# A change to a kernel

A Trainium2 kernel in raw Bass. Each change is traced through the code before it is run; then its result is given, and at the end why.

## The inputs

From the reference program:

~~~python
D_MODEL = 1024
BATCH = 1
SEQ = 512
DEPTH = 2
CHUNK = 64
Q_BLOCK = 128
HEAD_DIM = 64
N_HEADS_TOTAL = D_MODEL // HEAD_DIM
N_HEADS_B = N_HEADS_TOTAL // 4
N_HEADS_A = (N_HEADS_TOTAL - N_HEADS_B) // 2
N_HEADS_C = N_HEADS_TOTAL - N_HEADS_A - N_HEADS_B
DIFF_QK_DIM = HEAD_DIM // 2
DIFF_V_DIM = HEAD_DIM
WIDTH_A = N_HEADS_A * HEAD_DIM
WIDTH_B = N_HEADS_B * DIFF_V_DIM
WIDTH_C = N_HEADS_C * HEAD_DIM
B_QK_WIDTH = N_HEADS_B * 2 * DIFF_QK_DIM
D_MIX = WIDTH_A + WIDTH_B + WIDTH_C
IN_COLS = 3 * WIDTH_A + 2 * B_QK_WIDTH + WIDTH_B + 3 * WIDTH_C
LEFT_CHUNKS = 8
BAND = (LEFT_CHUNKS + 1) * CHUNK
REL_CLIP = 128
D_FF = 2816
NORM_EPS = 1e-6
NEG_INF = -1e30
FFN_RESIDUAL_WEIGHT = 0.5
N_META = 16
GROUP_HEAD_DIM = 64
D_MIX_2 = D_MODEL
ATTN_HEADS = 8
ATTN_HEAD_DIM = 64
D_ATTN = ATTN_HEADS * ATTN_HEAD_DIM
D_CONV = D_MIX_2 // 4
D_SC = D_MIX_2 - D_ATTN - D_CONV
CONV_KERNEL = 31
SC_KERNEL = 3
FFN_KERNEL = 3
RMS_EPS = 1e-6
LN_EPS = 1e-5
D_IN = sum(IN_SPLITS)
def setup_inputs(seed=0):
    out = dict(first_inputs(seed))
    for name, value in second_inputs(seed + 1).items():
        if name != "x":
            out[name + "_2"] = value
    return out
def setup_inputs(seed=0):
    import zlib
    import numpy as np
    out = dict(_drawn_inputs(seed))
    spreads = {}
    factors = {'diff_lambda_q1': 2.984,
     'diff_lambda_k1': 7.104,
     'a_dw_b_2': 4.28,
     'a_ln_g_2': 2.871,
     'a_ln_b_2': 8.0}
    for name, (base, spread) in spreads.items():
        noise = np.random.default_rng([zlib.crc32(name.encode()), seed]).standard_normal(out[name].shape)
        drawn = base * np.exp(spread * noise) if base else spread * noise
        out[name] = __import__('jax').numpy.asarray(drawn.astype(out[name].dtype))
    for name, factor in factors.items():
        out[name] = (out[name] * factor).astype(out[name].dtype)
    return out
~~~

## The kernel

This version passes the check below. Parts that the changes do not touch are left out, as marked.

~~~python
import math
from contextlib import ExitStack
import concourse.bass as bass
from concourse import mybir
F32 = mybir.dt.float32
F32R = mybir.dt.float32r
ALU = mybir.AluOpType
ACT = mybir.ActivationFunctionType
AX = mybir.AxisListType
P = 128
D = 1024
KD = D // P
FF = 2816
KF = FF // P
SEQ = 512
# ... lines 16 to 20 left out
UP_ITERS = FF // PAIR
# ... lines 22 to 72 left out
class Step:
    def __init__(self):
        self.vt = self.sc = None
        self.extra = None
        self.tiles, self.tr = [], []
        self.pairs, self.done = [], []
class Stack:
    def __init__(self, n, s, T, off, nh, TW, NT, GL, evf_layer, conv):
        self.n, self.s = n, s
        self.T, self.off = T, off
        self.nh, self.w = nh, T // nh
        self.TW, self.NT = TW, NT
        self.GL = GL
        self.evf_layer = evf_layer
        self.conv = conv
class Ffn:
    def __init__(self, gb, gb2, ev, hb, gate, up, upoff, down):
        self.gb, self.gb2, self.ev, self.hb = gb, gb2, ev, hb
        self.gate, self.up, self.upoff, self.down = gate, up, upoff, down
LAG1 = 2
OUT_FILL = [3, 2, 2, 2, 2, 1]
OUT_TILES = [(24, t) for t in range(8)] + [(25, t) for t in range(4)]
B_NORM = 24
T_ORDER = (0, 2, 1, 3)
FIRST, LAST = 2, UP_ITERS - 1
ROUNDS = LAST - FIRST
# ... lines 99 to 106 stand in the diff
    for s, st in enumerate(steps):
        st.pv = []
        if s < n:
            st.sc = s
            if s % 4 == 1:
                st.vt = s // 4
        if LAG1 <= s < n + LAG1:
            st.tr = [s - LAG1]
        if s > LAG1:
            st.pv = [s - LAG1 - 1]
            if st.pv[0] % 4 == 3:
                st.pairs = [st.pv[0] // 4]
    for p in range(7):
        tiles = [(3 * p + 3 + j, t) for j in range(3) for t in range(8)]
        for i in range(4):
            n = ([0, 8, 14, 19, 24] if p == 0 else [0, 6, 12, 18, 24])[i:i + 2]
            steps[4 * p + i].tiles = tiles[n[0]:n[1]]
    tiles = OUT_TILES
    for i, k in enumerate(OUT_FILL):
        steps[28 + i].tiles, tiles = tiles[:k], tiles[k:]
    for st in steps:
        st.parts = [st.tiles[0:2], st.tiles[2:4], st.tiles[4:]]
        st.done_in = [[g for g, t in part if t == 7] for part in st.parts]
        st.done = [g for part in st.done_in for g in part]
# ... lines 131 to 134 left out
    for st in steps:
# ... lines 136 to 143 left out
TEV1 = t_events1(STEPS1)
# ... lines 145 to 159 left out
def schedule2():
    steps = [Step() for s in range(UNITS2 + 3)]
    items = [("h", g, hf, t) for g in range(8, PW2) for hf in range(2) for t in range(8)]
    for s, st in enumerate(steps):
        st.sc = s if s < UNITS2 else None
        st.tr = s - 2 if 2 <= s < UNITS2 + 2 else None
        st.pv = s - 3 if s >= 3 else None
        st.vt = s // QB if s % QB == 1 and s < UNITS2 else None
        st.sums = SUMS_STEP.get(s, (None, None, None))
# ... lines 169 to 171 left out
        st.parts = [tiles[:a], tiles[a:c], tiles[c:]]
        st.pw = False
# ... lines 174 to 181 left out
    for st in steps:
        parts = [i for part in st.parts for i in part]
        st.halves = [(i[1], i[2]) for i in parts if i[0] == "h" and i[3] == 7]
        st.done = [g for g, hf in st.halves if hf == 1] + ([PW2] if ("w", 1, 1) in parts else [])
# ... lines 186 to 188 left out
    for st in steps:
# ... lines 190 to 197 left out
    return sum(k is not None for st in STEPS2[:step] for k in st.sums)
# ... lines 199 to 230 left out
def program(nc, I, out):
    with ExitStack() as ctx:
# ... lines 233 to 248 left out
        SS = sb("S", [P, 6, TM + META])
        S = [SS[:, i, :] for i in range(6)]
# ... lines 251 to 269 left out
        ps = ctx.enter_context(nc.psum_tensor("ps", [P, 8, 512], F32))
# ... lines 271 to 285 left out
        m1 = Record()
        m1.ohi = ab("m1_ohi", [P, KD, SEQ], F32R)
        m1.olo = ab("m1_olo", [P, KD, SEQ], F32R)
        m1.q = [ab(f"m1_q{i}", [P, SEQ]) for i in range(2)]
        m1.k = [ab(f"m1_k{i}", [P, SEQ]) for i in range(2)]
        m1.vt = [ab(f"m1_vt{i}", [P, SEQ]) for i in range(2)]
        m1.v = [ab(f"m1_v{i}", [P, 4, P]) for i in range(2)]
        m1.w = [ab(f"m1_w{i}", [P, 4, SEQ]) for i in range(3)]
        m1.scan = ab("m1_scan", [P, 2, SEQ + 1])
        m1.pt = [ab(f"m1_pt{i}", [P, 2, 4, P]) for i in range(2)]
        m1.slope = ab("m1_slope", [P, 4, P], F32R)
        m1.nmax = [ab(f"m1_nmax{i}", [P, 4]) for i in range(3)]
        m1.sums = [ab(f"m1_sums{i}", [P, 4]) for i in range(3)]
        m1.inv = [ab(f"m1_inv{i}", [P, 4]) for i in range(3)]
        m1.c1 = [ab(f"m1_c1{i}", [P, 2]) for i in range(3)]
        m1.nlam = ab("m1_nlam", [P, 1])
        tb = y[:, :, :].rearrange("p k t -> p (k t)")[:, 0:6 * SEQ].rearrange("p (h c) -> p h c", h=6)
        m1.ob, m1.sqb, m1.rb = tb[:, 0:2, :], tb[:, 2:4, :], tb[:, 4:6, :]
# ... lines 304 to 375 left out
        def semaphores(b):
# ... lines 377 to 385 left out
            s.hidden_hi = sem(f"{b}_hidden_hi")
            s.hidden_lo = sem(f"{b}_hidden_lo")
# ... lines 388 to 500 left out
        def split_hi(act, b, g, g2, slot, n=1024, into=None):
# ... lines 502 to 505 left out
            act.activation(into[:, 0:n], raw[slot][:, 0:n], ACT.Copy).then_inc(b.s.weights_hi, 1)
# ... lines 507 to 567 left out
        def pe_pre_sum(pe, g, h):
            c0, w = xcols(g, h)
# ... lines 570 to 572 left out
            if KIND[g][1] == "1":
                pe.matmul(ps[:, sum_bank(g, f"pre {h}"), 0:w], ones[:, 0:P], y[:, 0, c0:c0 + w],
                          start=True, stop=True).then_inc(e.norm_sums, 1)
                return
            for i in range(2):
                ins = pe.matmul(spare(g, h)[:, i, :], ones[:, 0:P], y[:, 0, c0 + i * (w // 2):c0 + (i + 1) * (w // 2)],
                                start=True, stop=True)
            ins.then_inc(e.norm_sums, 1)
        def pe_first(pe, b, g, gb, tiles):
            def view(bank, h, apart=False):
                t0, w = IN[g][h]
                return ps[:, bank, t0:t0 + w] if b.nh == 1 and not apart else ps[:, bank + h, 0:w]
# ... lines 585 to 624 left out
        def act_norm(act, idx, bank, dst, bias=None):
# ... lines 626 to 636 left out
        def act_pre_norm(act, g, h):
            t0, w = IN[g][h]
            act_norm(act, pre(g, h), sum_bank(g, f"pre {h}") if KIND[g][1] == "1" else spare(g, h), r[:, t0:t0 + w])
            if KIND[g] == "F1":
                act.activation(ye[:, t0:t0 + w], ps[:, sum_bank(g, f"pre {h}"), 0:w], ACT.Copy,
                               bias=EPS * EPS * D / P, scale=EPS / P).then_inc(e.eps_made, 1)
        def act_x_hi(act, g, col, h, p):
            t0, w = IN[g][h]
            c0, _ = xcols(g, h)
            act.wait_ge(e.x_new, 8 * g + 4 * h + p + 1)
            for c in (2 * p, 2 * p + 1):
                ins = act.activation(xhi[:, c, t0:t0 + w], x[:, c, c0:c0 + w], ACT.Copy, scale=gain(col, LAYER[g], c))
            ins.then_inc(e.x_hi, 1)
        def act_x_square(act, g, h, p):
            c0, w = xcols(g, h)
            act.activation(y[:, 2 * p:2 * p + 2, c0:c0 + w], x[:, 2 * p:2 * p + 2, c0:c0 + w],
                           ACT.Square).then_inc(e.x_squared, 1)
        def dve_x_lo(dve, g, col, h, p):
            t0, w = IN[g][h]
            c0, _ = xcols(g, h)
            dve.wait_ge(e.x_hi, 8 * g + 4 * h + p + 1)
            for c in (2 * p, 2 * p + 1):
                ins = dve.scalar_tensor_tensor(out=xlo[:, c, t0:t0 + w], in0=x[:, c, c0:c0 + w],
# ... lines 660 to 663 left out
        def dve_x_sum(dve, g, h, ch):
            c0, w = xcols(g, h)
            dve.wait_ge(e.x_squared, 8 * g + 4 * h + 4)
            for n in (4, 2):
                a = y[:, 0:n, c0:c0 + w]
                ch(dve.tensor_tensor(a, a, y[:, n:2 * n, c0:c0 + w], ALU.add))
                ch.wait()
            dve.tensor_tensor(y[:, 0, c0:c0 + w], y[:, 0, c0:c0 + w], y[:, 1, c0:c0 + w],
# ... lines 672 to 696 left out
        def act_yevac(act, b, g, m, post_col):
# ... lines 698 to 704 left out
            for o in range(2):
                c = 2 * m + o
                ins = act.activation(tview(b, y[:, c, OFF[g]:OFF[g] + b.T]), pview(b, obank(g, m, o)), ACT.Copy,
                                     scale=gain(post_col, LAYER[g], c))
            ins.then_inc(e.out_free, 1)
        def act_ypart(act, b, g, gb, nq, m, h, post_col):
# ... lines 711 to 724 left out
            for o in range(2):
                c = 2 * m + o
                ins = act.activation(y[:, c, y0:y0 + w], ps[:, b0 + o * step, 0:w], ACT.Copy,
# ... lines 728 to 737 left out
        def dve_edge(dve, g, ch, factor, nxt, third=None):
            dve_y_add(dve, g, 0)
            for h in range(2):
                t0, w = OUT[g][h]
                c0, _ = ycols(g, h)
# ... lines 743 to 746 left out
                def scaled(p):
                    ch(dve.scalar_tensor_tensor(out=t2(p), in0=y[:, 2 * p:2 * p + 2, c0:c0 + w], scalar=factor,
# ... lines 749 to 751 left out
                for p in range(4):
                    x2 = x[:, 2 * p:2 * p + 2, c0:c0 + w]
# ... lines 754 to 801 left out
        def pe_up_granule(pe, b, l, f, i, q, between=None):
# ... lines 803 to 807 left out
            apart = isinstance(i, int) and i == 0 and not b.conv
            for o in range(2):
                if o == 1 and between is not None:
                    between()
                for kk in range(4):
                    k = 4 * (q % 2) + kk
                    bank, wcol = 4 * (q // 2) + 2 * o, kk * PAIR + o * P
                    if apart:
# ... lines 816 to 911 left out
        def pe_ffn(pe, b, g, f):
# ... lines 913 to 930 left out
            pe_out(pe, b, g, f.gb(l) + UP_GRAN, DOWN_Q, hhi, hlo,
                   lambda k: pe.wait_ge(b.s.hidden_lo, f.hb(l) + k + 1),
                   lambda: pe.wait_ge(b.s.hidden_free, f.ev(l) + 2 * UP_ITERS + CR))
        def act_ffn(act, b, g, f):
            l = LAYER[g]
            gb = f.gb(l)
            def hi_split(i, q):
                split_hi(act, b, gb + 4 * i + q, f.gb2(l) + 2 * i + q // 2, q % 2)
            def first_tap(i, up):
                for o in range(2):
                    act.wait_ge(b.s.up_in, 2 * f.hb(l) + 4 * i + 2 * up + o + 1)
                    act.activation(S[2 + 2 * up + o][:, 0:b.T], S[o][:, 2:2 + b.T], ACT.Copy,
                                   scale=tap(l, 2, 2 * i + o, up)).then_inc(b.s.last_tap, 1)
            n = f.hb(l) // KF
            def sums_hi(count, q):
                act.wait_ge(b.s.sums_made, STRASSEN_GRAN * n + count)
                act.activation(sumhi[q % 2][:, :], wsum[:, :], ACT.Copy).then_inc(b.s.sums_hi, 1)
            def hidden_hi(k):
                act.wait_ge(b.s.hidden_done, f.hb(l) + k + 1)
                act.activation(hhi[:, k, 0:b.T], hf[:, k, 0:b.T], ACT.Copy,
                               scale=-1.0 if k >= 2 * FIRST and k % 2 == 0 else 1.0).then_inc(b.s.hidden_hi, 1)
            def blocks_hi(i, q, count):
                act.wait_ge(b.s.weights_landed[q % 2], 16 * (f.gb2(l) + 2 * i + q // 2) + 16)
                act.wait_ge(b.s.granules_done, gb + 4 * i + q + 1)
                act.activation(blocks(whi[q % 2]), blocks(raw[q % 2]), ACT.Copy).then_inc(b.s.weights_hi, 1)
                sums_hi(count, q)
            def corner(i):
                act.wait_ge(b.s.granules_done, gb + 4 * i + 4 + CR)
                act.wait_ge(b.s.hidden_free, f.ev(l) + 2 * i + 1 + CR)
                act.activation(S[0][:, SEQ // 2:SEQ], ps[:, 4, 0:SEQ // 2], ACT.Copy).then_inc(b.s.corner_out, 1)
            def x_scaled():
                for c in range(KD):
                    ins = act.activation(xg[:, c, :], x[:, c, OFF[g]:OFF[g] + SEQ], ACT.Copy,
                                         scale=gain(PRE[KIND_AT[g]], l, c))
                ins.then_inc(b.s.x_scaled, 1)
            def t_hi(*cs):
                for c in cs:
                    j = T_ORDER[c]
                    act.wait_ge(b.s.t_made, 4 * n + c + 1)
                    act.activation(thi[:, j, :, :], tsum[:, j, :, :], ACT.Copy).then_inc(b.s.t_hi, 1)
# ... lines 971 to 976 left out
            def hidden(i):
                if b.conv:
                    first_tap(i, 1)
                hi_split(i + 1, 2)
                for o in range(2):
                    act.wait_ge(b.s.hidden_done, f.hb(l) + 2 * i + o + 1)
                    act.activation(hhi[:, bass.ds(2 * i + o, 1), 0:b.T].rearrange("p a t -> p (a t)"),
                                   S[4 + o][:, 0:b.T], ACT.Copy).then_inc(b.s.hidden_hi, 1)
            hi_split(0, 3)
# ... lines 986 to 992 left out
            hi_split(1, 1)
# ... lines 994 to 996 left out
            if b.conv:
                with act.Fori(1, UP_ITERS) as i:
                    hi_split(i, 3)
                    silu(i)
                    hi_split(i + 1, 0)
                    hi_split(i + 1, 1)
                    hidden(i)
            else:
                hi_split(1, 3)
                silu(1)
                t_hi(0, 1)
                hi_split(2, 0)
                t_hi(2, 3)
                hi_split(2, 1)
                if g == 0:
                    act_constants(act)
                blocks_hi(FIRST, 2, 1)
                with act.Fori(0, ROUNDS) as j:
                    i = FIRST + j
                    blocks_hi(i, 3, 2 * j + 2)
                    silu(i)
                    hi_split(i + 1, 0)
                    corner(i)
# ... lines 1020 to 1029 stand in the diff
                    hidden_hi(k)
                hi_split(LAST + 1, 2)
                for k in range(16, KF):
                    hidden_hi(k)
                if g == 0:
                    act.wait_ge(s_revd, 16)
                    b0 = rev_dram[0:1, P - 1:P]
                    src = bass.AP(tensor=b0.tensor, offset=b0.offset, ap=[[640, 12], [-1, P], [1, SEQ]])
                    act.dma_start(tbias_dram, src).then_inc(s_tbias, 16)
            act_out(act, b, g, gb + UP_GRAN, f.gb2(l) + UP_GRAN // 2, DOWN_Q, 3)
        def out_hi(act, b, g, gb, gb2, qs, j):
            nq, late = len(qs), LATE[g][0]
            m, q = divmod(j, nq)
            into = home(g, m, q)[0]
            n = qs[q] * PAIR
            if m not in LATE[g] and not (KIND[g] == "M2" and m == 1):
                split_hi(act, b, gb + j, gb2 + j // 2, j % 2, n)
                return
            if KIND[g][0] == "F":
                act.wait_ge(b.s.granules_done, gb + nq * late + {0: -1, 1: 0, 2: 1, 3: 1, 4: 2, 5: 2}[q] + CR)
            elif m == 1:
                act.wait_ge(b.s.granules_done, gb - (1 - q) + CR)
            elif m == late and q == 0:
                act.wait_ge(b.s.pv_done, (LAYER[g] + 1) * (UNITS1 if b.n == 1 else UNITS2))
            split_hi(act, b, gb + j, gb2 + j // 2, j % 2, n, into)
        def act_out(act, b, g, gb, gb2, qs, first=2):
# ... lines 1056 to 1058 left out
            def hi_split(j):
                out_hi(act, b, g, gb, gb2, qs, j)
# ... lines 1061 to 1065 left out
            for j in range(nq * late):
                if j == nq:
                    act.preload_act_table_set("natural_log_exp_and_others")
                if first <= j + 2 < nq * late + 2 * (KIND[g][0] == "F"):
                    hi_split(j + 2)
                if j == 0 and KIND[g] == "M2":
                    for i in range(nq * late, nq * late + 2):
                        hi_split(i)
                if j == nq * late - 1 and KIND[g][0] == "M":
                    for i in range(nq * late + (2 if KIND[g] == "M2" else 0), nq * DOWN_PAIRS):
                        hi_split(i)
# ... lines 1077 to 1081 left out
            if KIND[g][0] == "F":
                for i in range(nq * late + 2, nq * DOWN_PAIRS):
                    hi_split(i)
# ... lines 1085 to 1125 left out
        def dve_ffn(dve, b, g, f, ch):
# ... lines 1127 to 1167 left out
            def hidden_lo(k):
                dve.wait_ge(b.s.hidden_hi, f.hb(l) + k + 1)
                if k >= 2 * FIRST and k % 2 == 0:
                    ins = dve.scalar_tensor_tensor(out=hlo[:, k, 0:b.T], in0=hf[:, k, 0:b.T], scalar=-1.0,
                                                   in1=hhi[:, k, 0:b.T].bitcast(F32), op0=ALU.mult, op1=ALU.subtract)
                else:
                    ins = dve.tensor_tensor(hlo[:, k, 0:b.T], hf[:, k, 0:b.T], hhi[:, k, 0:b.T].bitcast(F32),
                                            ALU.subtract)
                ins.then_inc(b.s.hidden_lo, 1)
# ... lines 1177 to 1252 left out
            def own_lo(i):
                for o in range(2):
                    dve.wait_ge(b.s.hidden_hi, f.hb(l) + 2 * i + o + 1)
                    h = bass.ds(2 * i + o, 1)
                    dve.tensor_tensor(hlo[:, h, 0:b.T].rearrange("p a t -> p (a t)"), S[4 + o][:, 0:b.T],
                                      hhi[:, h, 0:b.T].rearrange("p a t -> p (a t)").bitcast(F32),
                                      ALU.subtract).then_inc(b.s.hidden_lo, 1)
# ... lines 1260 to 1294 left out
            gate(1)
            t_sums()
            lo_split(2, 0)
            t_lo()
            lo_split(2, 1)
            plain_up(1)
            sums_split(FIRST, 2, 1)
            if g == 0:
                dve_constants(dve, ch)
            per = 2 * 2 + 4
            with dve.Fori(0, ROUNDS) as j:
                base, n0 = ch.base, ch.n
                ch.base = base + j * per
                i = FIRST + j
                sums_split(i, 3, 2 * j + 2)
                dve.wait_ge(b.s.hidden_done, f.hb(l) + 2 * i)
                gate(i)
                lo_split(i + 1, 0)
                lo_split(i + 1, 1)
                up(i, j + 1)
                sums_split(i + 1, 2, 2 * j + 3)
                hidden(i)
                assert ch.n == n0 + per, ch.n - n0
            ch.base, ch.n = base, n0 + per * ROUNDS
# ... lines 1319 to 1327 stand in the diff
            for k in range(BESIDE_LAST, 11):
                hidden_lo(k)
            lo_split(LAST + 1, 2)
            for k in range(11, 18):
                hidden_lo(k)
            lo_split(LAST + 1, 3)
            for k in range(18, KF):
                hidden_lo(k)
            dve_out(dve, b, g, gb + UP_GRAN, DOWN_Q, ch, 4)
        def dve_out(dve, b, g, gb, qs, ch, first=2):
            nq = len(qs)
            for j in range(first, DOWN_PAIRS * nq):
                hi, lo = home(g, *divmod(j, nq))
                split_lo(dve, b, gb + j, j % 2, qs[j % nq] * PAIR, handover=(qs is OUT_Q and j == 2), hi=hi, lo=lo)
            if KIND[g][1] == "1" and g + 1 < NSTAGES and KIND[g + 1][1] == "2":
                dve.wait_ge(b1.s.weights_split, LAYERS * b1.GL + CR)
                dve.sem_inc(b2.s.weights_split, CR)
            factor = 0.5 if KIND[g] == "F1" else 1.0
            if g + 1 == NSTAGES:
                dve_edge(dve, g, ch, factor, None)
                return
            for j in range(2 if KIND[g][0] == "F" else 3):
                first_lo(dve, g + 1, j)
            dve_edge(dve, g, ch, factor, PRE[KIND_AT[g + 1]],
                     (lambda: first_lo(dve, g + 1, 2)) if KIND[g][0] == "F" else None)
        def act_first(act):
# ... lines 1354 to 1363 left out
            act.activation(whi[2][:, :], raw2[:, :], ACT.Copy).then_inc(b1.s.weights_hi, 1)
# ... lines 1365 to 1388 left out
                for j in range(3):
                    g = 3 * p + j
                    src = win1[bass.ds(l * D, D), QKV1[p][j]:QKV1[p][j] + P]
                    load_raw(sp, b, mgb(l) + g, g % 2, src, (8, P))
                if p == 1:
                    sp.wait_ge(e.norm_sums, pre(3 * l + 1, 1))
                    sp.wait_ge(s_tbias, 16)
                    for h in (0, 2, 4):
                        sp.dma_start(tb[:, h:h + 2, :],
                                     tbias_dram[l * 6 + h:l * 6 + h + 2, :, :].rearrange("h p c -> p h c")).then_inc(
                                         s_tb[h // 2], 16)
            sp_wout(sp, b, l, mgb(l) + 24, wout1)
        def sp_wout(sp, b, l, gb, W):
            for m in range(DOWN_PAIRS):
                for q in range(2):
                    src = W[bass.ds(l * D + q * 512, 512), m * PAIR:(m + 1) * PAIR]
                    load_raw(sp, b, gb + 2 * m + q, q, src, (4, PAIR))
        def gbank1(g):
            return g if g < 4 else g % 2
        def sbank(u, h, m):
            return 4 + 2 * h + m if KINDS[u // 4] == "B" else 4 + 2 * (u % 2) + h
        def unit1(u):
            p, j = divmod(u, 4)
            return p, j, KINDS[p], P * (j + 1)
# ... lines 1413 to 1419 stand in the diff
            U = l * UNITS1
            TE = l * len(TEV1)
            def gtile(g, t):
                if t == 0:
                    pe.wait_ge(s.weights_split, mgb(l) + g + 1 + CR)
                    if g > 3:
                        pe.wait_ge(s.columns_out, l * 24 + g + 1)
                ins = tile_mm(pe, b, gbank1(g), g % 2, t * P, xhi[:, t, :], xlo[:, t, :], t == 0, t == 7)
                if t == 7:
                    ins.then_inc(s.granules_done, 1)
            def otile(g, t):
                q = g - 24
                o, kk = (t // 4, t % 4) if q == 0 else (t % 2, t // 2)
                if t == 0:
                    pe.wait_ge(s.weights_split, mgb(l) + g + 1 + CR)
                if q == 0 and kk == 0:
                    pe.wait_ge(s.columns_out, l * 24 + 23 + o + CR)
                k = 4 * q + kk
                if o == 0 or q == 0:
                    pe.wait_ge(s.o_hi_out, l * 8 + k + 2)
                    pe.wait_ge(s.o_lo_out, l * 8 + k + 2)
                    if KINDS[k] == "B":
                        pe.wait_ge(s.b_lo, l + 1)
                ins = tile_mm(pe, b, obank(sub, 0, o), g % 2, kk * PAIR + o * P, m1.ohi[:, k, :], m1.olo[:, k, :],
# ... lines 1444 to 1449 left out
            def scores(u):
# ... lines 1451 to 1453 left out
                if u >= 3 and apart(u - 3):
                    pe.wait_ge(s.transposed_out, TE + TEV1["p", u - 3, 1] + 2)
                maps = 2 if kind == "B" else 1
                rows = 64 // maps
                for h in range(2):
                    for m in range(maps):
                        a = 64 * h + rows * m
                        ins = pe.matmul(ps[:, sbank(u, h, m), 0:n], m1.q[p % 2][a:a + rows, P * j:P * j + P],
                                        m1.k[p % 2][a:a + rows, 0:n], start=True, stop=(maps == 1))
                if kind == "B":
                    pe.wait_ge(s.slopes, l + 1)
                    for h in range(2):
                        for m in range(2):
                            ins = pe.matmul(ps[:, sbank(u, h, m), 0:n], m1.slope[:, 2 * (p - 3) + h, :],
                                            distr[:, SEQ - n:SEQ], start=False, stop=True)
                ins.then_inc(s.scores_done, 1)
            def vtrans(p):
                e = TEV1["v", p]
                pe.wait_ge(s.columns_out, l * 24 + 3 * p + 3 + CR)
                pe.wait_ge(s.transposed_out, TE + e + 1)
                for t in range(4):
                    ins = pe.transpose(ps[:, 2, P * t:P * t + P], m1.vt[p % 2][:, P * t:P * t + P], ident[:, :])
                ins.then_inc(s.transposed, 1)
            def ptrans(u, h):
# ... lines 1478 to 1489 stand in the diff
                p, j, kind, n = unit1(u)
                pe.wait_ge(s.transposed_out, TE + TEV1["p", u, 1] + 2)
                if u == 0:
                    pe.wait_ge(s.columns_out, l * 24 + 4 + CR)
                if j == 0:
                    pe.wait_ge(s.o_hi_out, l * 8 + p + 1)
                    pe.wait_ge(s.o_lo_out, l * 8 + p + 1)
                for t in range(j + 1):
                    for h in range(2):
                        ins = pe.matmul(ps[64 * h:64 * h + 64, 3, P * j:P * j + P],
                                        m1.v[p % 2][:, t, 64 * h:64 * h + 64], m1.pt[u % 2][:, h, t, :],
                                        start=(t == 0), stop=(t == j))
                ins.then_inc(s.pv_done, 1)
            def norm_sums(c):
                pe.wait_ge(s.b_act_steps, l * 2 + 1)
                pe.wait_ge(s.transposed_out, TE + TEV1["x", c] + 1)
                ins = pe.matmul(ps[:, 2, :], bd[:, :], m1.sqb[:, c, :], start=True, stop=True)
                ins.then_inc(s.transposed, 1)
            if l == 0:
                pe_constants(pe)
            pe_first(pe, b, sub, mgb(l), [[(gbank1(g), t * P, t, t == 0, t == 7) for t in range(8)] for g in range(3)])
            for st in STEPS1:
                for u in st.tr:
                    ptrans(u, 0)
                    if apart(u):
                        ptrans(u, 1)
                for u in st.pv:
                    if u % 4:
                        pv(u)
# ... lines 1519 to 1526 left out
                for u in st.tr:
                    if not apart(u):
# ... lines 1529 to 1531 left out
                for u in st.pv:
                    if u % 4 == 0:
                        pv(u)
# ... lines 1535 to 1540 left out
                if st.extra is not None:
                    norm_sums(1)
            for t in range(4, 8):
                otile(25, t)
            pe_out(pe, b, sub, mgb(l) + 24, OUT_Q, m1.ohi, m1.olo, begun=1)
        def act_mix1(act, l):
            b, s = b1, b1.s
            sub = l * 3 + 1
            U = l * UNITS1
            TE = l * len(TEV1)
            def hi_split(g):
                split_hi(act, b, mgb(l) + g, mgb2(l) + g // 2, g % 2)
            hi_split(3)
            split_hi(act, b, mgb(l) + 4, mgb2(l) + 2, 0, into=whi[0])
            act_pre_norm(act, sub, 0)
            act_pre_norm(act, sub, 1)
            def outputs(p_):
                act.wait_ge(s.pv_done, U + 4 * p_ + 4)
                if KINDS[p_] == "B":
                    act.activation(m1.ob[:, p_ - 3, :], ps[:, 3, :], ACT.Copy).then_inc(s.o_hi_out, 1)
                    if p_ == 4:
                        act.wait_ge(s.o_hi_out, l * 8 + p_ + 2)
                        act.activation(m1.sqb[:, :, :], m1.ob[:, :, :], ACT.Square).then_inc(s.b_act_steps, 1)
                else:
                    act.activation(m1.ohi[:, p_, :], ps[:, 3, :], ACT.Copy).then_inc(s.o_hi_out, 1)
            def transposed(v, h):
                nn = unit1(v)[3]
                act.wait_ge(s.transposed, TE + TEV1["p", v, h] + 1)
# ... lines 1569 to 1575 stand in the diff
                    act.wait_ge(s.max_done, l * MAX1 + u + 1)
                    for i in range(2):
                        w = m1.w[u % 3][:, i, 0:n]
                        ins = act.activation(w, w, ACT.Exp, bias=m1.nmax[u % 3][:, i:i + 1],
                                             accum_out=m1.sums[u % 3][:, i:i + 1])
                    ins.then_inc(s.exp_done, 1)
                    return
                act.wait_ge(s.transposed, TE + TEV1["p", u - 3, 1] + 1)
                for h in range(2):
                    act.wait_ge(s.max_done, l * MAX1 + 12 + 2 * (u - 12) + h + 1)
                    for m in range(2):
                        ins = act.activation(m1.w[u % 3][:, 2 * m + h, 0:n], ps[:, sbank(u, h, m), 0:n], ACT.Exp,
                                             bias=m1.nmax[u % 3][:, 2 * h + m:2 * h + m + 1],
                                             accum_out=m1.sums[u % 3][:, 2 * m + h:2 * m + h + 1])
                ins.then_inc(s.exp_done, 1)
                act.wait_ge(s.exp_done, U + u + 1)
                act.sem_inc(s.scores_free, 1)
            def sigmoids(u):
                p, j, kind, n = unit1(u)
                w = m1.w[u % 3]
                act.wait_ge(s.scores_done, U + u + 1)
                act.wait_ge(s.transposed, TE + TEV1["p", u - 3, 1] + 1)
                S_ = ps[:, sbank(u, 0, 0):sbank(u, 0, 0) + 2, 0:n]
                act.activation(w[:, 0:2, 0:n], S_, ACT.Sigmoid)
                act.activation(w[:, 2:4, 0:n], S_, ACT.Sigmoid, scale=-1.0).then_inc(s.exp_done, 1)
                act.wait_ge(s.exp_done, U + u + 1)
                act.sem_inc(s.scores_free, 1)
            for h in range(4):
                ins = act.activation(m1.slope[:, h, :], ident[:, :], ACT.Copy, scale=-SLOPE[h])
            ins.then_inc(s.slopes, 1)
            for n_step, st in enumerate(STEPS1):
                for v in st.tr:
# ... lines 1608 to 1613 stand in the diff
                if st.sc is not None and KINDS[st.sc // 4] == "C":
                    sigmoids(st.sc)
                for v in st.tr:
                    if not apart(v):
# ... lines 1618 to 1625 stand in the diff
                if st.vt is not None:
                    act.wait_ge(s.transposed, TE + TEV1["v", st.vt] + 1)
                    act.activation(m1.v[st.vt % 2][:, :, :].rearrange("p a b -> p (a b)"), ps[:, 2, :],
                                   ACT.Copy).then_inc(s.transposed_out, 1)
                for g in st.done_in[2]:
                    if g < 24:
                        hi_split(g + 2)
                if st.extra is not None:
                    for c in range(2):
                        act.wait_ge(s.transposed, TE + TEV1["x", c] + 1)
                        act.activation(m1.rb[:, c, :], ps[:, 2, :], ACT.Ln, bias=eps[:, :],
                                       scale=1.0 / 64).then_inc(s.transposed_out, 1)
                    act.wait_ge(s.transposed_out, TE + TEV1["x", 1] + 2)
                    act.activation(m1.rb[:, :, :], m1.rb[:, :, :], ACT.Exp, scale=-0.5).then_inc(s.b_act_steps, 1)
                if n_step == B_NORM + 2:
                    act.wait_ge(s.b_scaled, l + 1)
                    for c in range(2):
                        ins = act.activation(m1.ohi[:, 3 + c, :], m1.ob[:, c, :], ACT.Copy,
                                             scale=par[:, bass.ds(l + PAR_SUBLN, 1)])
                    ins.then_inc(s.b_hi, 1)
            act_out(act, b, sub, mgb(l) + 24, mgb2(l) + 12, OUT_Q)
        def dve_mix1(dve, l, ch):
            b, s = b1, b1.s
            sub = l * 3 + 1
            U = l * UNITS1
            TE = l * len(TEV1)
# ... lines 1652 to 1705 left out
            def logits(u):
# ... lines 1707 to 1714 left out
                if kind == "A":
                    if u >= 3:
                        dve.wait_ge(s.transposed, TE + TEV1["p", u - 3, 1] + 1)
# ... lines 1718 to 1728 left out
            def outputs(p_):
                dve.wait_ge(s.o_hi_out, l * 8 + p_ + 2)
                if KINDS[p_] == "B":
                    dve.sem_inc(s.o_lo_out, 1)
                else:
                    dve.tensor_tensor(m1.olo[:, p_, :], ps[:, 3, :], m1.ohi[:, p_, :].bitcast(F32),
                                      ALU.subtract).then_inc(s.o_lo_out, 1)
            for n_step, st in enumerate(STEPS1):
# ... lines 1737 to 1746 left out
                for n in ([n_step - 1] if n_step - 1 in DEFER1 else []) + ([n_step] if n_step not in DEFER1 else []):
# ... lines 1748 to 1750 left out
                    for p_ in STEPS1[n].pairs:
                        outputs(p_)
# ... lines 1753 to 1781 left out
        def sp_mix2(sp, l):
            for g in range(OUT2):
# ... lines 1784 to 1786 left out
                c0 = COLS2[col2(g)]
                row = l * D if c0 else l * KD * P
                load_raw(sp, b2, g2b(l) + g, g % 2, win2[bass.ds(row, D), c0:c0 + P], (8, P))
# ... lines 1790 to 1809 left out
        def pe_mix2(pe, l):
# ... lines 1811 to 1813 left out
            TE = l * len(TEV2)
# ... lines 1815 to 1865 left out
            def scores(u):
# ... lines 1867 to 1875 left out
                for c0, c1, x_ in parts:
                    for h in range(2):
                        a = 64 * h
                        pe.matmul(ps[:, sbank2(u, h, x_), 0:c1 - c0], m2.q[p % 2][a:a + 64, t0:t0 + P],
                                  m2.k[p % 2][a:a + 64, c0:c1], start=True, stop=False)
                for c0, c1, x_ in parts:
                    d = max(c0, n - nq)
                    for h in range(2):
                        o = ps[:, sbank2(u, h, x_), 0:c1 - c0]
                        pe.matmul(o, sel[64 * h:64 * h + FROWS, 2 * p + h:2 * p + h + 1].to_broadcast([FROWS, P]),
                                  m2.nfx[64 * h:64 * h + FROWS, c0:c1], start=False, stop=False)
                    for h in range(2):
                        o = ps[:, sbank2(u, h, x_), 0:c1 - c0]
                        ins = pe.matmul(o[:, d - c0:c1 - c0], identr[:, :], negr[:, d - (n - nq):c1 - (n - nq)],
                                        start=False, stop=True)
                ins.then_inc(s.scores_done, 1)
            def vtrans(p, n_step):
                e = TEV2["v", p]
                pe.wait_ge(s.columns_out, l * NCOL + QKV2[p] + 3 + CR)
                pe.wait_ge(s.transposed_out, TE + e + 1)
# ... lines 1896 to 1903 left out
            def ptrans(u, h, n_step):
# ... lines 1905 to 1907 left out
                pe.wait_ge(s.transposed_out, TE + TEV2["p", u, h] + 1)
                if h == 0:
                    bank, c0 = tail_bank(qb)
                    if bank == 6:
                        pe.wait_ge(s.sums_read, XE + sums_before(n_step) + 1)
                    ins = pe.transpose(ps[0:2 * META, bank, c0:c0 + P], m2.wf[u % 3][:, 0:2 * META], ident[:, :])
# ... lines 1914 to 1917 left out
            def pv(u):
                p, qb, t0, nq, n = unit2(u)
                pe.wait_ge(s.transposed_out, TE + TEV2["p", u, 1 if qb else 0] + 2)
                if qb == 0:
                    pe.wait_ge(s.transposed_out, TE + TEV2["v", p] + 2)
                if qb < 2:
                    pe.wait_ge(s.o_hi_out, l * 8 + 2 * p + qb + 1)
                c0 = P * max(qb - 1, 0)
                ins = pe.matmul(ps[:, 3, c0:c0 + nq], m2.v16[p % 2][:, :], m2.pt16[u % 2][:, 0:nq],
                                start=True, stop=(qb == 0))
                for t in range(qb):
                    for h in range(2):
                        ins = pe.matmul(ps[64 * h:64 * h + 64, 3, c0:c0 + nq], m2.v[p % 2][:, t, 64 * h:64 * h + 64],
                                        m2.pt[u % 2][:, h, t, :], start=False, stop=(t == qb - 1))
                ins.then_inc(s.pv_done, 1)
            def sums(k, n_step):
# ... lines 1934 to 1937 left out
                    pe.wait_ge(s.ln_squared, l + 1)
                    mat, srcs = ones, [m2.lsq[:, 0, :], m2.lsq[:, 1, :]]
                else:
                    pe.wait_ge(s.head_squared, l * 8 + HEADS_ORDER.index(k) + 1)
                    mat, srcs = bd, [head_tile(k)]
                pe.wait_ge(s.sums_read, XE + SUMS2.index(k) + 1)
                if n_step >= UNITS2:
                    pe.wait_ge(s.exp_done, U + UNITS2)
                if n_step > UNITS2:
                    pe.wait_ge(s.transposed_out, TE + TEV2["p", UNITS2 - 1, 0] + 2)
                for bank, (t0, w) in zip((SUMS_BANK, SUMS_BANK + 1), halves(b)):
                    for j, src in enumerate(srcs):
                        ins = pe.matmul(ps[:, bank, 0:w], mat[:, 0:P], src[:, t0:t0 + w],
                                        start=(j == 0), stop=(j == len(srcs) - 1))
                ins.then_inc(s.sums_done, 1)
            def fill(items):
                for kind, *a in items:
                    {"h": htile, "w": wtile, "o": otile}[kind](*a)
            pe_first(pe, b, sub, g2b(l), [[(gbank(g), t * P, t, t == 0, t == 7) for t in range(8)] for g in range(3)])
            for g in range(3, 8):
                for t in range(8):
                    if g == 3 and t == 4:
                        pe_pre_sum(pe, sub, 1)
                    gtile(g, t)
# ... lines 1962 to 1972 stand in the diff
                    ptrans(st.tr, 1, n_step)
                fill(st.parts[1])
                if st.sums[1] is not None:
                    sums(st.sums[1], n_step)
                if st.vt is not None:
                    vtrans(st.vt, n_step)
                fill(st.parts[2])
                if st.sums[2] is not None:
                    sums(st.sums[2], n_step)
            sums(3, len(STEPS2))
            for o in range(2):
                ins = otile(o, 7)
            ins.then_inc(s.granules_done, 1)
            pe.wait_ge(s.weights_split, g2b(l) + OUT2 + 2 + 1 + CR)
            pe.wait_ge(s.transposed_out, TE + len(TEV2) + 1)
            pe.wait_ge(s.o_hi_out, l * 8 + 9)
            for o in range(2):
                if o == 1:
                    pe.wait_ge(s.sums_read, XE + len(SUMS2) + 1)
                for k in range(4, 8):
                    omm(1, o, k, k == 4, False)
            for o in range(2):
                ins = otile(o, 3)
# ... lines 1996 to 2002 left out
        def act_mix2(act, l):
# ... lines 2004 to 2006 left out
            TE = l * len(TEV2)
            XE = l * len(SUMS2)
            def hi_split(g):
                split_hi(act, b, g2b(l) + g, g2b2(l) + g // 2, g % 2, n_of(g))
            hi_split(3)
# ... lines 2012 to 2021 left out
            for g in range(2, 8):
                if g > 2:
                    hi_split(g + 2)
                if g == 3:
                    act.wait_ge(s.forget_sums, l + 1)
                    for a in (0, 64):
                        ins = act.activation(m2.nfx[a:a + 8, :], m2.nf, ACT.Copy)
# ... lines 2029 to 2033 left out
            def transposed(v, h):
                p, qb, t0, nq, n = unit2(v)
                act.wait_ge(s.transposed, TE + TEV2["p", v, h] + 1)
                if h == 0 and v >= 2:
                    act.wait_ge(s.pv_done, U + v - 1)
                if h == 0:
                    src = ps[0:2 * META, 6, 0:P] if qb == QB - 1 else ps[0:2 * META, 2, 3 * P:4 * P]
                    ins = act.activation(m2.pt16[v % 2][:, :], src, ACT.Copy)
                if qb:
                    ins = act.activation(m2.pt[v % 2][:, h, 0:qb, :].rearrange("p a b -> p (a b)"),
                                         ps[:, 2, 0:P * qb], ACT.Copy)
                ins.then_inc(s.transposed_out, 1)
            def norm(u):
                n = unit2(u)[4]
                act.wait_ge(s.inv_done, U + u + 1)
                for h in range(2):
                    w = m2.w[u % 3][:, h, 0:n]
                    ins = act.activation(w, w, ACT.Copy, scale=m2.inv[u % 3][:, h:h + 1])
                ins.then_inc(s.probs_done, 1)
            def exps(u):
                n = unit2(u)[4]
                act.wait_ge(s.max_done, U + u + 1)
                if u >= 3:
                    v = u - 3
                    act.wait_ge(s.transposed, TE + TEV2["p", v, 1 if unit2(v)[1] else 0] + 1)
# ... lines 2059 to 2063 left out
            def outputs(v):
                p, qb, t0, nq, n = unit2(v)
                if qb in (0, QB - 1):
                    act.wait_ge(s.pv_done, U + v + 1)
                    dst, src = (y[:, p, 0:META], ps[:, 3, 0:META]) if qb == 0 else (y[:, p, META:TM], ps[:, 3, :])
                    act.activation(dst, src, ACT.Copy).then_inc(s.o_hi_out, 1)
# ... lines 2070 to 2097 left out
            def hi(c):
                act.wait_ge(s.head_scaled, l * 8 + HEADS_ORDER.index(c) + 1)
                act.activation(m2.ohi[:, c, :], y[:, c, :], ACT.Copy,
                               scale=gain(PAR_HEADG, l, c)).then_inc(s.head_hi, 1)
            def pw_out(o):
                act.wait_ge(s.granules_done if o else s.pw_done, g2b(l) + PW2 + 1 + CR if o else l + 1)
                act.activation(tview(b, y[:, 4 + o, :]), pview(b, 0), ACT.Copy).then_inc(s.pw_out, 1)
            for n_step, st in enumerate(STEPS2):
# ... lines 2106 to 2130 left out
                if st.vt is not None:
                    act.wait_ge(s.transposed, TE + TEV2["v", st.vt] + 1)
                    act.activation(m2.v16[st.vt % 2][:, :], ps[0:2 * META, 7, 0:P], ACT.Copy)
                    act.activation(m2.v[st.vt % 2][:, :, :].rearrange("p a b -> p (a b)"), ps[:, 2, :],
                                   ACT.Copy).then_inc(s.transposed_out, 1)
                if st.pv is not None:
                    if st.pv == UNITS2 - 1:
                        square(3)
                    outputs(st.pv)
                for g in st.done:
                    hi_split(g + 2)
# ... lines 2142 to 2146 left out
                if n_step == LN_STEP + 3:
# ... lines 2148 to 2154 left out
                    act.activation(m2.ahi[:, :, :], aconv[:, :, :], ACT.Copy).then_inc(s.ln_silu, 1)
# ... lines 2156 to 2162 left out
        def dve_mix2(dve, l, ch):
# ... lines 2164 to 2166 left out
            TE = l * len(TEV2)
# ... lines 2168 to 2356 left out
        PSIZE = [96, 106, 124, 88, 88, 88]
        PCOL = [0, 96, 202, 326, 414, 502]
# ... lines 2359 to 2411 left out
        def dve_setup(dve, ch):
# ... lines 2413 to 2422 left out
            def copies(h, ps_):
                for p in ps_:
                    dve.wait_ge(s_xt, 4 * h + p + 1)
                    c0, w = xcols(0, h)
                    dve.tensor_copy(x[:, 2 * p:2 * p + 2, c0:c0 + w],
# ... lines 2428 to 2482 left out
        def act_constants(act):
            act.wait_ge(s_const, 1)
            act.activation(identr[:, :], ident[:, :], ACT.Copy).then_inc(s_round, 1)
            for i in range(4):
                a = 32 * i
                act.activation(sel[a:a + 32, :], ident[a:a + 32, a:a + 8], ACT.Copy).then_inc(s_round, 1)
# ... lines 2489 to 2491 left out
            act.activation(negr[:, :], negc[:, :], ACT.Copy).then_inc(s_round, 1)
            act.activation(distr[:, :], dist[:, :], ACT.Copy).then_inc(s_round, 1)
# ... lines 2494 to 2512 left out
        def pe_params(pe):
# ... lines 2514 to 2520 left out
            for i in range(1, 6):
                n_ = PSIZE[i]
                c0 = PCOL[i] - PSIZE[0]
                pe.transpose(ps[:, 3, c0:c0 + n_], prow[i][0:n_, :], ident[0:n_, 0:n_]).then_inc(s_pt, 1)
# ... lines 2525 to 2560 left out
        def _(act):
# ... lines 2562 to 2570 left out
            for a in range(4):
                for h in range(2 if a < 2 else 1):
                    act.wait_ge(s_ot, 2 * a + h + 1)
                    act.activation(xout[:, a, 512 * h:512 * h + 512], ps[:, 2 * a + h, :], ACT.Copy).then_inc(s_oh, 1)
# ... lines 2575 to 2630 left out
~~~

## The check

Each version is built for the chip and then run in the instruction-level simulator with its race detector on. The run must end, and the outputs must be finite and agree with the reference within bounds. A version can fail by a data race, a semaphore race, a deadlock, NaN or inf, wrong values, a read of memory that it has not written, or a refusal by the build. The simulator fills memory that was never written with NaN and refuses most reads of bytes that still belong to an earlier tile.

## Change 1, to the kernel above

~~~diff
--- before.py
+++ after.py
@@ -99,8 +99,8 @@
 STRASSEN_GRAN = 2 * ROUNDS + 2
 COMBINED = ROUNDS + 1
 EARLY = UP_ITERS - 1
-BESIDE_LAST = 8
-DEFER1 = (27, 30)
+BEFORE_SILU, BESIDE_LAST = 6, 8
+DEFER1 = (27,)
 def schedule1():
     n = UNITS1
     steps = [Step() for s in range(n + LAG1 + 1)]
@@ -1020,10 +1020,12 @@
                     hi_split(i + 1, 1)
                     blocks_hi(i + 1, 2, 2 * j + 3)
                 blocks_hi(LAST, 3, STRASSEN_GRAN)
+                for k in range(2, BEFORE_SILU):
+                    hidden_hi(k)
                 silu(LAST)
-                for k in range(2, BESIDE_LAST):
+                hi_split(LAST + 1, 0)
+                for k in range(BEFORE_SILU, BESIDE_LAST):
                     hidden_hi(k)
-                hi_split(LAST + 1, 0)
                 corner(LAST)
                 hi_split(LAST + 1, 1)
                 for k in range(BESIDE_LAST, 16):
@@ -1319,9 +1321,11 @@
             sums_split(LAST, 3, STRASSEN_GRAN)
             dve.wait_ge(b.s.hidden_done, f.hb(l) + 2 * LAST)
             gate(LAST)
-            for k in range(2, BESIDE_LAST):
+            for k in range(2, BEFORE_SILU):
                 hidden_lo(k)
             lo_split(LAST + 1, 0)
+            for k in range(BEFORE_SILU, BESIDE_LAST):
+                hidden_lo(k)
             lo_split(LAST + 1, 1)
             up(LAST, COMBINED)
             hidden(LAST)
@@ -1413,7 +1417,9 @@
         def apart(u):
             return all(KINDS[v // 4] != "B" for v in (u + 1, u + 2) if v < UNITS1)
         def tbank(u, h):
-            return 4 + 2 * ((u + 1) % 2) if h == 1 and apart(u) else 2
+            return 4 + 2 * ((u + 1) % 2) if apart(u) and (h == 1 or u % 4 == 0) else 2
+        def tcol(u, h):
+            return SEQ // 2 if h == 1 and apart(u) and u % 4 == 0 else 0
         def pe_mix1(pe, l):
             b, s = b1, b1.s
             sub = l * 3 + 1
@@ -1478,12 +1484,13 @@
                 p, j, kind, n = unit1(u)
                 if h == 0:
                     pe.wait_ge(s.probs_done, U + u + 1)
-                if h == 1 and apart(u):
+                if tbank(u, h) != 2:
                     pe.wait_ge(s.scores_free, U + min(u + 2, UNITS1) + CR)
                 else:
                     pe.wait_ge(s.transposed_out, TE + TEV1["p", u, h] + 1)
                 for t in range(j + 1):
-                    ins = pe.transpose(ps[:, tbank(u, h), P * t:P * t + P], m1.w[u % 3][:, h, P * t:P * t + P],
+                    c0 = tcol(u, h) + P * t
+                    ins = pe.transpose(ps[:, tbank(u, h), c0:c0 + P], m1.w[u % 3][:, h, P * t:P * t + P],
                                        ident[:, :])
                 ins.then_inc(s.transposed, 1)
             def pv(u):
@@ -1569,7 +1576,7 @@
                 if v >= 2:
                     act.wait_ge(s.pv_done, U + v - 1)
                 act.activation(m1.pt[v % 2][:, h, :, :].rearrange("p a b -> p (a b)")[:, 0:nn],
-                               ps[:, tbank(v, h), 0:nn], ACT.Copy).then_inc(s.transposed_out, 1)
+                               ps[:, tbank(v, h), tcol(v, h):tcol(v, h) + nn], ACT.Copy).then_inc(s.transposed_out, 1)
             def exps(u):
                 p, j, kind, n = unit1(u)
                 if kind == "A":
@@ -1608,6 +1615,9 @@
                     transposed(v, 0)
                     if apart(v):
                         transposed(v, 1)
+                if n_step == 30:
+                    for p_ in st.pairs:
+                        outputs(p_)
                 for g in st.done_in[0]:
                     if g < 24:
                         hi_split(g + 2)
@@ -1618,8 +1628,9 @@
                         transposed(v, 1)
                 if st.sc is not None and KINDS[st.sc // 4] != "C":
                     exps(st.sc)
-                for p_ in st.pairs:
-                    outputs(p_)
+                if n_step != 30:
+                    for p_ in st.pairs:
+                        outputs(p_)
                 for g in st.done_in[1]:
                     if g < 24:
                         hi_split(g + 2)
@@ -1962,11 +1973,11 @@
             for n_step, st in enumerate(STEPS2):
                 if st.tr is not None:
                     ptrans(st.tr, 0, n_step)
-                if st.pv is not None:
-                    pv(st.pv)
                 if st.sc is not None:
                     scores(st.sc)
                 fill(st.parts[0])
+                if st.pv is not None:
+                    pv(st.pv)
                 if st.sums[0] is not None:
                     sums(st.sums[0], n_step)
                 if st.tr is not None and unit2(st.tr)[1] > 0:
~~~

### Trace

1. The diff, in order.
   - `DEFER1` loses 30, which affects DVE `outputs` timing in mix1, and `BEFORE_SILU = 6` is new.
   - `act_ffn`: `hidden_hi(2..5)` moves before `silu(LAST)`, and `hi_split(LAST + 1, 0)` moves between the hidden groups. Touched: `hhi`, `whi`, `hidden_hi`, `weights_hi`.
   - `dve_ffn`: `lo_split(LAST + 1, 0)` moves between k=5 and k=6.
   - `tbank`/`tcol`: for apart units with `u % 4 == 0`, h=0 leaves bank 2 and shares the h=1 bank; h=1 starts at column 256.
   - `ptrans`: the wait is chosen by bank, and the destination uses `tcol`.
   - `transposed` (ACT): reads at `tcol`.
   - `act_mix1`: at step 30, `outputs` moves before the sigmoids.
   - `pe_mix2`: `pv` moves behind `scores` and `fill(st.parts[0])`.

2. FFN tail. Can the earlier `hidden_hi(2..5)` block `silu(LAST)` for ever? It waits `hidden_done >= f.hb(l) + k + 1`, at most hb+6. With FIRST = 2, hidden blocks 4 and 5 belong to round i=2, and UP_ITERS = 11 if PAIR = 256, so LAST = 10. DVE itself passes `hidden_done` hb+20 before `gate(LAST)`. The counts come from work ahead of this point, so the wait is met.

3. ACT order is now hh2..5, silu, split 0, hh6, hh7, `corner`, split 1. DVE order is gate(LAST), hl2..5, lo split 0, hl6, hl7, lo split 1. Silu needs gate, and silu's new ACT predecessors need only old hidden blocks. Lo split 0 needs hi split 0, which follows silu directly. hl6 needs hh6, after that split. Both lists pair off in the same order and `BEFORE_SILU` is defined at module level. No cycle is seen. Any aliasing of `hhi` lies in left-out allocation lines.

4. Step 30 of mix1. `schedule1` gives `pv = s - 3 = 27` and 27 % 4 = 3, so pair 6. PE issues `ptrans(28, 0)`, `ptrans(28, 1)`, then `pv(27)` in the `if u % 4` loop, ahead of the left-out lines. ACT does transposed(28, 0), transposed(28, 1), then outputs(6), waiting `pv_done >= U + 28`. Does `pv(27)` need the sigmoids of step 30? It waits `transposed_out` for unit 27, done at step 29. It does not, so ACT cannot hold itself up.

5. DVE outputs(6) without deferral waits `o_hi_out >= l * 8 + 8`, which ACT's pair 6 raises; that depends on `pv(27)` only. `ptrans(28)` before it needs `probs_done` 29. The exact DVE place of that probability work is in left-out lines. Later, `pv(28)` waits `o_hi_out` and `o_lo_out` at l*8+8, which pair 6 supplies. The deferral change closes on printed counts.

6. New banks. `apart(u)` holds when neither u+1 nor u+2 is kind B. With A in units 0–11, B in 12–19 and C from 20 (the split that `max_done` with `u - 12` and `p_ - 3` imply), units with u % 4 == 0 that qualify are 0, 4, 8, 20, 24, 28. For each, u+1 is odd, so the bank is 4 + 2·1 = 6. Since j = 0, nn = 128. h=0 takes columns 0–127 and h=1 columns 256–383, both inside the 512-column bank.

7. Is bank 6 free of scores? Unit 1 uses `sbank` 6 and 7. `ptrans(0, 0)` waits `scores_free >= U + 2 + CR`, covering units 0 and 1. Middle, u=20: 22 units, so unit 21 is released. Last, u=28: `min(30, 32)`, so unit 29 is released. The next user, unit u+3, waits `transposed_out` on `TEV1["p", u - 3, 1] + 2`. Scores on either side are ordered, and these are waits h=1 already had.

8. Does h=0 leaving bank 2 upset bank 2? `vtrans` and later bank-2 transposes wait `transposed_out` up to their own event, and ACT drains in order. The destination `m1.pt[v % 2]` still waits `pv_done >= U + v - 1`. This closes.

9. What orders h=1's PE write against ACT's read of h=0, now in one bank? PE runs:
   `ptrans(u, 0)` / `if apart(u): ptrans(u, 1)`.
   For u=0 the first waits `probs_done` 1 and `scores_free`, writes bank 6 columns 0–127 over 128 partitions, and increments `transposed`. ACT `transposed(0, 0)` waits `transposed >= TE + TEV1["p", 0, 0] + 1`, met by that increment alone, and reads `ps[:, 6, 0:128]`. PE's second call tests `tbank(u, h) != 2`, so it waits the same already-met `scores_free`, then writes columns 256–383 of bank 6. It does not wait for `transposed_out` of event (0, 0), and ACT does not wait for event (0, 1).

10. Could another wait order them? For v >= 2, ACT also waits `pv_done >= U + v - 1`, i.e. `pv(v - 2)`. For v=28 that is `pv(26)`, issued in step 29, before either transpose of unit 28. It puts nothing behind `ptrans(28, 1)`. For v=0 there is no such wait. Event (u, 1) is a separate key and a separate increment. In the old code h=0 was in bank 2 and h=1 in bank 6, so the same overlap touched two banks; the non-apart h=1 in bank 2 waited for `transposed_out`.

11. Do disjoint columns suffice? The Trainium skill's PSUM page says a TensorE write and a ScalarE read on one bank and quadrant collide even at disjoint columns, giving PSUM_COLLISION and wrong reads. Both accesses cover all four quadrants of bank 6. Queue order on PE does not order ACT. The pair is therefore unordered, at six units per layer.

12. mix2 `pv`. At step s it is unit s-3, now after `scores(s)`. ACT's `transposed(v, 0)` needs `pv(v - 2)`, issued one step earlier, and `outputs` needs this step's `pv`. `ptrans(tr, 1)` and sums[0] still follow `pv`. Whether parts[0] ever needs this step's `pv` is decided in left-out item lists; nothing printed shows a cycle.

13. Weighing: the FFN reorder, the step-30 move and the mix2 move close on what is printed. The bank-6 sharing leaves a PE write and an ACT read of one bank without order, first at unit 0 of layer 0. The remaining doubt is that the columns are disjoint, so a check by bytes alone would not object. The forecast is a PSUM bank conflict in mix1's transposes.

Verdict before the run: it fails with a data race (chance of passing: 33 in 100).

### Result

The version failed with a data race.

~~~text
PsumBankConflict: PSUM bank conflict (core 0): Activation READ(ps) and the earlier PE WRITE(ps) both use PSUM bank 6, partitions 0-31, and nothing orders them: the earlier instruction is PE instruction #2384 and engine Activation is only synchronized with PE instructions through #2383.
Prior Instruction I-11293 :  PE Matmult wait:S[b1_scores_free]>=4 out=[dt.float32@ps_set+3328:[[4096, 128], [1, 128]]] in=[dt.float32@ident_set:[[128, 128], [1, 128]], dt.float32@m1_w0_set+512:[[2048, 128], [1, 128]]] start_tensor_calc=True stop_tensor_calc=True is_transpose=True tile_size=(128, 128) tile_position=(0, 0)  update:S[b1_transposed]++1
Current Instruction I-1699 : ACT Activation wait:S[b1_transposed]>=2 out=[dt.float32@m1_pt0_set:[[1024, 128], [1, 128]]] in=[dt.float32@ps_set+3072:[[4096, 128], [1, 128]], 0, 1, 0] func=ActivationFunctionType.Copy  update:S[b1_transposed_out]++1
~~~

## Trying a fix

Step 9 found it. PE #2384 is `ptrans(0, 1)`, writing ps+3328 after `b1_scores_free` 4; ACT I-1699 is `transposed(0, 0)`, reading ps+3072 after `b1_transposed` 2, which covers only #2383. ACT must count event (v, 1) before either read of the shared bank.

~~~diff
--- before.py
+++ after.py
@@ -1573,5 +1573,5 @@
             def transposed(v, h):
                 nn = unit1(v)[3]
-                act.wait_ge(s.transposed, TE + TEV1["p", v, h] + 1)
+                act.wait_ge(s.transposed, TE + TEV1["p", v, 1 if tbank(v, 0) != 2 else h] + 1)
                 if v >= 2:
                     act.wait_ge(s.pv_done, U + v - 1)
~~~

Both writes of bank 6 now precede both ACT reads. Scores of unit u+3 still wait for the second read. PE's h=1 transpose waits only for `scores_free`, and ACT needed it directly afterwards anyway, so no cycle arises. Pairs in bank 2 keep their own events, since their h=1 write waits for ACT. The main risk is a second fault hidden so far, in the step-30 move or in mix2's later `pv`, where left-out lines matter. Chance of passing: 77 in 100.

The patched version passed the check.

The pass confirms that ordering both transposes before the first copy closes the bank 6 fault, and that no further fault shows with the change's other moves in place; none of those was tested alone. The version was not run on a chip. The patch cures the fault and keeps the whole change. It gives up the overlap of ACT's h=0 copy with PE's h=1 transpose for units whose heads share the bank.

## Why change 1 failed

The rule that decides the case comes from the Trainium skill's PSUM page and from the message: a bank and a quadrant are what two engines must not share unordered, and disjoint columns do not help.

In the kernel before the change, h=0 of the six units in step 6 used bank 2 and h=1 used bank 6, so ACT's wait for event (u, 0) and PE's `scores_free` wait for h=1 were enough between the h=0 read and the h=1 write. A run on the chip can go wrong in the same way: the page measures PSUM_COLLISION and wrong reads for this pairing. That is not run here.

The trace in hindsight. Steps 9 to 11 decided it, and they hold. The message shows the pair at unit 0, the first place that step 13 named.

The result settles step 13's doubt: the checker objects to a shared bank although the columns are disjoint. Steps 3, 5 and 12 rested partly on left-out lines; the patched version keeps those three moves and passes.

To carry over. When a change packs two PE outputs that were in separate PSUM banks into disjoint columns of one bank, on partitions of the same quadrant, and another engine reads them, check that the reader of the first waits for the second write too, or that the second write waits for that read.
